# A change to a kernel

A Trainium2 kernel in raw Bass. Each change is traced through the code before it is run; then its result is given, and at the end why.

## The inputs

From the reference program:

~~~python
D_MODEL = 1024
BATCH = 1
SEQ = 512
DEPTH = 2
N_MIXERS = 2
N_LAYERS_A = (DEPTH + 1) // 2
N_LAYERS_B = DEPTH // 2
PLE_DIM = 256
CONV_A_WIDTH = 3
D_RNN = D_MODEL
LRU_BLOCK = 256
N_LRU_BLOCKS = D_RNN // LRU_BLOCK
CONV_B_WIDTH = 4
RG_C = 8.0
N_GROUPS = 4
EXPERTS_PER_GROUP = 8
N_EXPERTS = N_GROUPS * EXPERTS_PER_GROUP
TOP_K = 2
D_EXPERT = 512
ROUTE_BLOCK = 128
EPS = 1e-6
DEPTH_2 = 1
HEAD_DIM = 64
MIX_WIDTH = D_MODEL
NSA_WIDTH = MIX_WIDTH // 2
DSA_WIDTH = MIX_WIDTH - NSA_WIDTH
NSA_HEADS = NSA_WIDTH // HEAD_DIM
NSA_KV_HEADS = 2
NSA_KV_W = NSA_KV_HEADS * HEAD_DIM
DSA_HEADS = DSA_WIDTH // HEAD_DIM
DSA_KV_HEADS = 2
DSA_KV_W = DSA_KV_HEADS * HEAD_DIM
IDX_HEADS = 4
IDX_DIM = 64
CMP_BLOCK = 32
CMP_STRIDE = 16
CMP_HIDDEN = 256
SEL_BLOCK = 64
SEL_TOPN = 16
WINDOW = 512
DSA_TOPK_MAX = 256
ROPE_THETA = 10000.0
Q_BLOCK = 128
SEL_Q_BLOCK = 64
NEG = -1e30
FORCE = 1e6
ATTN_SCALE = HEAD_DIM ** -0.5
IN_COLS = sum(IN_WIDTHS)
_drawn_inputs = setup_inputs
def setup_inputs(seed=0):
    out = dict(first_inputs(seed))
    for name, value in second_inputs(seed + 1).items():
        if name != "x":
            out[name + "_2"] = value
    return out
def setup_inputs(seed=0):
    import zlib
    import numpy as np
    out = dict(_drawn_inputs(seed))
    spreads = {}
    factors = {'b_rgate_b': 8.0,
     'b_igate_b': 8.0,
     'b_router_group': 5.059,
     'norm_ple': 3.431,
     'b_ple_gate': 8.0,
     'norm_gain_2': 8.0,
     'nsa_q_gain_2': 8.0,
     'nsa_kc_gain_2': 32.721,
     'nsa_ks_gain_2': 8.0,
     'nsa_kw_gain_2': 8.0,
     'cmp_pe_k_2': 8.0,
     'cmp_k_b1_2': 31.984,
     'cmp_pe_v_2': 16.018,
     'cmp_v_b1_2': 64.0,
     'dsa_q_gain_2': 8.0,
     'dsa_k_gain_2': 8.0}
    for name, (base, spread) in spreads.items():
        noise = np.random.default_rng([zlib.crc32(name.encode()), seed]).standard_normal(out[name].shape)
        drawn = base * np.exp(spread * noise) if base else spread * noise
        out[name] = __import__('jax').numpy.asarray(drawn.astype(out[name].dtype))
    for name, factor in factors.items():
        out[name] = (out[name] * factor).astype(out[name].dtype)
    return out
~~~

## The kernel

This version passes the check below. Parts that the changes do not touch are left out, as marked.

~~~python
from contextlib import ExitStack
import numpy as np
import concourse.bass as bass
from concourse import mybir
ALU = mybir.AluOpType
ACT = mybir.ActivationFunctionType
F32 = mybir.dt.float32
I32 = mybir.dt.int32
X = mybir.AxisListType.X
P = 128
S_ = 512
D = 1024
NT = S_ // P
KT = D // P
NE = 32
CAP = 48
NOVF = (2 * S_) // CAP
NB = NE + NOVF
RING = 5
UNIT = 4096
# ... lines 21 to 23 left out
NCMP = 31
AR = 23600
# ... lines 26 to 32 stand in the diff
]
OFF = {}
# ... lines 35 to 51 left out
    def did(self, inst):
        inst.then_inc(self.sem, 1)
        self.n += 1
    def wait(self):
        self.eng.wait_ge(self.sem, self.n)
class Unit:
    def __init__(self, slot, ap, src, landed, freed, before):
        self.slot, self.ap, self.src, self.landed, self.freed, self.before = slot, ap, src, landed, freed, before
def build(nc, t_):
    ctx = ExitStack()
    with ctx:
        S = Sems(nc, ctx)
        def sb(name, shape, dt=F32):
            return ctx.enter_context(nc.sbuf_tensor(name, shape, dt))
        def dram(name, shape, dt=F32):
# ... lines 67 to 77 left out
        idx = sb("idx", [P, NB], I32)
        banks = [ctx.enter_context(nc.psum_tensor(f"ps{i}", [P, 512], F32)) for i in range(8)]
# ... lines 80 to 87 stand in the diff
            return S[name], per * l + v
        dve_steps = []
        def steps(dve):
            if not dve_steps:
                dve_steps.append(Steps(dve, S["dve_step"]))
            return dve_steps[0]
        def cs(name):
            a, b = OFF[name]
            return cst[:, a:b]
# ... lines 97 to 105 left out
        ident = cs("ident")
        ones = cs("ones")
# ... lines 108 to 112 left out
        def plan(key, src, width, *freed, slots=RING):
            s = min(range(slots), key=lambda q: last[q][0] if q in last else -1)
            before = last[s][1].freed if s in last else ()
            if s >= RING and key[1] == 1 and s in last and last[s][1].key[1] == 0:
                before = before + (("b_y", 8),)
            loads = sum(1 for u in planned if u.slot == s and u.src is not None) + (src is not None)
            u = Unit(s, SLOTS[s][:, 0:width], src, 16 * loads, freed, before)
            u.key = key
            units[key] = u
            last[s] = (len(planned), u)
            planned.append(u)
        W = t_["wall"]
        wat = iter(range(W.shape[0]))
        wp_src, spare_freed = {}, {}
        def plan_moe(l):
# ... lines 128 to 136 left out
            for c in range(2):
                plan(("ple", l, c), W[next(wat)], UNIT, ("pg", 8 * l + 7 + c))
        for q in range(2):
# ... lines 140 to 146 stand in the diff
        plan(("gates", 0), W[next(wat)], UNIT, ("b_gm", 16))
        plan("b_scratch", None, UNIT, ("b_y", 8))
        plan(("b", 2), W[next(wat)], UNIT, ("b_mm", 12))
# ... lines 150 to 156 stand in the diff
            plan(("at", g_), W[next(wat)][:, 0:8 * w_], 8 * w_, ("at_mm", 4 * c + 4))
        for kv in range(2):
# ... lines 159 to 167 left out
        def sp_load(sp, key):
# ... lines 169 to 171 left out
            sp.dma_start(u.ap, u.src).then_inc(S[f"ring{u.slot}"], 16)
        def pe_unit(pe, key):
            pe.wait_ge(S[f"ring{units[key].slot}"], units[key].landed)
# ... lines 175 to 184 stand in the diff
        }
        PIECES = [(0, 0), (0, 1), (1, 0), (1, 1), (0, 2), (1, 2), (0, 3), (1, 3)]
        PLE_DONE = [PIECES.index((1, i)) + 1 for i in range(NT)]
        diag = gbuf[:, 1, 6 * P:8 * P].rearrange("p (a b) -> p a b", a=2)
        def row_no(n, i):
            return 4 * n + i if n < 6 else 24 + 2 * i + n - 6
        def tn(n):
            return n if n < 6 else 6
# ... lines 193 to 208 left out
            dve.tensor_scalar(rs, rs, 1.0 / D, EPS, ALU.mult, ALU.add).then_inc(S["n_dve"], 1)
# ... lines 210 to 216 left out
            dve.scalar_tensor_tensor(row_dst(n, i), h[:, i, :], rs, gbuf[:, n % 2, :], ALU.mult, ALU.mult).then_inc(S["n_dve"], 1)
        def pe_trans(pe, n, i):
            t = 4 * tn(n) + i
            src = row_dst(n, i)
            turn = diag[:, i % 2, :]
            if n in (1, 2, 4, 5):
                name, v = NORMS[n][3](i)
                pe.wait_ge(S[name], v)
            else:
                pe.wait_ge(S["n_dve"], 3 * row_no(n, i) + 3)
            for hf in range(2):
                b = 4 + (2 * t + hf) % 4
                if t >= 2:
                    pe.wait_ge(S["n_evd"] if hf else S["n_eva"], t - 1)
                for k in range(4):
                    kk = 4 * hf + k
                    if n in (3, 7):
                        mm = pe.matmul(banks[b][:, k * P:(k + 1) * P], src[:, kk * P:(kk + 1) * P], turn, start=True, stop=True)
                    else:
                        mm = pe.transpose(banks[b][:, k * P:(k + 1) * P], src[:, kk * P:(kk + 1) * P], ident)
                mm.then_inc(S["n_pe"], 1)
# ... lines 238 to 244 left out
            dve.tensor_copy(xT[:, 4:8, i * P:(i + 1) * P], banks[4 + (2 * t + 1) % 4][:].rearrange("p (k c) -> p k c", k=4)).then_inc(S["n_evd"], 1)
        def gain_cols(n):
            l = n // 4 if n in (1, 4) else n // 5
            return cs("gffn" if n in (1, 4) else "gple")[:, 8 * l:8 * l + 8]
        def row_scale(n, i):
            k = row_no(n, i) % 8
            return rsb[:, k:k + 1]
        def dve_scale(dve, n, i):
            k = row_no(n, i)
            rs = rsb[:, k % 8:k % 8 + 1]
            dve.wait_ge(S["n_act"], 2 * k + 1)
            dve.tensor_scalar(rs, rs, 1.0 / D, EPS, ALU.mult, ALU.add).then_inc(S["n_dve"], 1)
            dve.wait_ge(S["n_act"], 2 * k + 2)
            dve.reciprocal(rs, rs).then_inc(S["n_dve"], 2)
        def dve_gain_trans(dve, n, i):
            t = 4 * tn(n) + i
            for hf in range(2):
                g = gain_cols(n)[:, 4 * hf:4 * hf + 4]
                dve.wait_ge(S["n_pe"], 2 * t + 1 + hf)
                dve.tensor_tensor(xT[:, 4 * hf:4 * hf + 4, i * P:(i + 1) * P], banks[4 + (2 * t + hf) % 4][:].rearrange("p (k c) -> p k c", k=4),
                                  g.unsqueeze(2).broadcast_to([P, 4, P]), ALU.mult).then_inc(S["n_evd" if hf else "n_eva"], 1)
# ... lines 266 to 269 left out
            dve.tensor_scalar(rs, rs, 1.0 / D, EPS, ALU.mult, ALU.add).then_inc(S["n_dve"], 1)
# ... lines 271 to 275 left out
            dve.tensor_scalar(diag[:, i % 2, :], ident, rs, None, ALU.mult).then_inc(S["n_dve"], 1)
        def act_gain(act, n, i):
            t = 4 * tn(n) + i
            g = cs("gmix")[:, 8 * (n // 7):8 * (n // 7) + 8]
            act.wait_ge(S["n_pe"], 2 * t + 1)
            for k in range(4):
                o = act.activation(xT[:, k, i * P:(i + 1) * P], banks[4 + 2 * t % 4][:, k * P:(k + 1) * P], ACT.Copy, scale=g[:, k:k + 1])
            o.then_inc(S["n_eva"], 1)
        def dve_gain(dve, n, i):
            t = 4 * tn(n) + i
            g = cs("gmix")[:, 8 * (n // 7) + 4:8 * (n // 7) + 8]
            dve.wait_ge(S["n_pe"], 2 * t + 2)
            dve.tensor_tensor(xT[:, 4:8, i * P:(i + 1) * P], banks[4 + (2 * t + 1) % 4][:].rearrange("p (k c) -> p k c", k=4),
                              g.unsqueeze(2).broadcast_to([P, 4, P]), ALU.mult).then_inc(S["n_evd"], 1)
        def pe_xT(pe, n, i):
            pe.wait_ge(S["n_eva"], 4 * tn(n) + i + 1)
            pe.wait_ge(S["n_evd"], 4 * tn(n) + i + 1)
        def pool_gain(pool, n):
# ... lines 294 to 300 stand in the diff
            sp.dma_start(gbuf[:, 0, :], t_["rows"][0:1, :].broadcast_to([P, D])).then_inc(S["g0"], 16)
            sp.dma_start(cst[:], t_["cst"]).then_inc(S["cst"], 16)
# ... lines 303 to 355 left out
        gT = ar(4096, KT, 512)
# ... lines 357 to 391 left out
        def dve_mixer_a(dve):
# ... lines 393 to 396 left out
            for c in range(8):
# ... lines 398 to 405 left out
                dve.wait_ge(S["a_u1"], c + 1)
                for z in range(2):
# ... lines 408 to 468 stand in the diff
                            ("mm", 4), ("mo", 4), ("pm", 4), ("po", 4),
                            ("cmpb", NOVF, 32), ("eo", NOVF), ("one_s", 8, CAP), ("one_b", 8, NB), ("t0", 4, 2), ("t1", 4, 2)):
            RT[name] = ar(at, *dims)
# ... lines 472 to 553 stand in the diff
            def TT(out, a, b_, op):
                st.did(dve.tensor_tensor(out, a, b_, op))
            def RD(out, a, op):
                st.did(dve.tensor_reduce(out, a, X, op))
# ... lines 558 to 561 left out
                    st.did(dve.tensor_scalar(out, a, s1, s2, op, op2))
            rk, cnt = RT["rc"][:, 0:128], RT["rc"][:, 128:160]
# ... lines 564 to 570 stand in the diff
            TT(RT["q2"], RT["q2"], RT["sg"], ALU.mult)
            st.wait()
# ... lines 573 to 605 left out
            TS(qm, q, -1.0, ALU.add, s2=0.0, op2=ALU.max)
            st.wait()
# ... lines 608 to 614 stand in the diff
                st.wait()
                RD(sr, mp, ALU.add)
# ... lines 617 to 621 left out
                for m, p_, w_, at0, op, edge in (("mm", "pm", "wm", 0, ALU.is_lt, NE - 2.5), ("mo", "po", "wo", 8, ALU.is_gt, NE - 0.5)):
# ... lines 623 to 631 left out
                    TT(RT[w_][:, 4 * r:4 * r + 4], wt[:, 4 * r:4 * r + 4], RT[m], ALU.mult)
                    st.wait()
# ... lines 634 to 640 stand in the diff
            TT(RT["cmpb"], cum.unsqueeze(1).broadcast_to([P, NOVF, 32]), cs("iotab").unsqueeze(2).broadcast_to([P, NOVF, 32]), ALU.is_le)
# ... lines 642 to 647 left out
            dve.tensor_copy(ovf_i[l][:, NOVF:NOVF + 1], cum[:, 31:32]).then_inc(S["ovf"], 1)
            for r in range(2):
                yield
                sr, br_ = RT[f"sr{r}"], RT[f"br{r}"]
                for i in range(NT):
                    st.did(dve.tensor_scalar(RT["one_s"][:, 4 * r + i, :], cs("iotas")[:, 0:CAP], sr[:, i:i + 1], None, ALU.is_equal))
                    o = dve.tensor_scalar(RT["one_b"][:, 4 * r + i, :], cs("iotas")[:, 0:NB], br_[:, i:i + 1], cs("tok")[:, i:i + 1], ALU.is_equal, ALU.mult)
                    o.then_inc(S["hot"], 1)
# ... lines 656 to 658 left out
            dve.tensor_copy(idx[0:CAP, :], banks[7][0:CAP, 0:NB]).then_inc(S["ix"], 1)
        xeT = ar(0, 2, KT, 4 * CAP)
        sl, hh, hT, yy = ar(3072, 2, 512), ar(4096, 2, 512), ar(5120, 2, 4 * CAP), ar(5504, 2, 1024)
        selw = ar(7552, NT, P)
# ... lines 663 to 672 left out
        def y_rows(e_, half):
            rows = slice(64, 64 + CAP) if e_ == NE - 1 else slice(0, CAP)
# ... lines 675 to 715 stand in the diff
        def act_gu(act, l, e_):
            act.wait_ge(*M("gu", l, e_ + 1))
            if e_ >= 2:
                act.wait_ge(*M("hh", l, e_ - 1))
            act.activation(sl[0:CAP, e_ % 2, :], banks[0][0:CAP, :], ACT.Silu).then_inc(S["sl"], 1)
        def dve_gu(dve, l, e_):
            dve.wait_ge(*M("sl", l, e_ + 1))
            if e_ >= 2:
                dve.wait_ge(*M("ht", l, e_ - 1))
            dve.tensor_tensor(hh[0:CAP, e_ % 2, :], sl[0:CAP, e_ % 2, :], banks[1][64:64 + CAP, :], ALU.mult).then_inc(S["hh"], 1)
        def pe_ht(pe, l, e_):
            pe.wait_ge(*M("hh", l, e_ + 1))
            if e_ >= 1:
                pe.wait_ge(*M("hTc", l, e_))
# ... lines 730 to 758 left out
            dve.tensor_copy(y_rows(e_, 1), banks[3][64:64 + CAP, :]).then_inc(S["yb"], 1)
        def pe_pp(pe, l, g):
            i, c = divmod(g, 2)
            if g == 0:
                pe.wait_ge(*M("ix", l, 1))
                pe.wait_ge(*M("pT", l, 16))
                pe.wait_ge(*M("wp", l, 16))
            else:
                pe.wait_ge(*M("ppc", l, g))
            for k in range(2):
                mm = pe.matmul(banks[7][:], pT[:, k, i * P:(i + 1) * P], wp[:, k, 512 * c:512 * c + 512], start=(k == 0), stop=(k == 1))
            mm.then_inc(S["pp"], 1)
        def act_pp(act, l, g):
            i, c = divmod(g, 2)
            act.wait_ge(*M("pp", l, g + 1))
# ... lines 774 to 785 stand in the diff
            pe.wait_ge(*M("tw", l, 1))
            pe.wait_ge(*M("ppc", l, 8))
            for i in range(NT):
                mm = pe.transpose(banks[7][:, i * P:(i + 1) * P], selw[:, i, :], ident)
            mm.then_inc(S["tt"], 1)
        def act_turn(act, l):
            act.wait_ge(*M("tt", l, 1))
            act.activation(RT["turned"], banks[7][:], ACT.Copy).then_inc(S["ttc"], 1)
        def overflow_blocks(e, l):
            e.wait_ge(*M("ovf", l, 1))
            return e.value_load(ovf_i[l][0:1, NOVF:NOVF + 1], min_val=0, max_val=NOVF)
        def sp_moe(sp, l):
# ... lines 798 to 803 left out
                    nv = overflow_blocks(sp, l)
# ... lines 805 to 815 stand in the diff
                    pe_xt(pe, l, e_ // 4 + 1, e_ % 4)
                if e_ == 7:
                    pe.wait_ge(*M("hot", l, 8))
                    for m in range(8):
                        mm = pe.matmul(banks[7][0:CAP, 0:NB], RT["one_s"][:, m, :], RT["one_b"][:, m, :], start=(m == 0), stop=(m == 7))
                    mm.then_inc(S["ixmm"], 1)
# ... lines 822 to 830 left out
        def act_moe(act, l):
            act_router(act, l)
            for e_ in range(NE):
# ... lines 834 to 842 stand in the diff
                    nv = overflow_blocks(act, l)
# ... lines 844 to 847 left out
            return nv
# ... lines 849 to 860 stand in the diff
                    dve_xt(dve, l, e_ // 4 + 1, e_ % 4)
# ... lines 862 to 897 left out
        def dve_rows_back(dve, l, i):
            wm = RT["wm"]
# ... lines 900 to 905 left out
                dve.scalar_tensor_tensor(h[:, i, :], yg[2 * i + r], wm[:, 4 * r + i:4 * r + i + 1], h[:, i, :], ALU.mult, ALU.add).then_inc(S["cmb"], 1)
# ... lines 907 to 955 left out
        def pe_ovf(pe, l, nv):
            def block(k_):
                ovf_begin(pe, l, k_)
                pe.wait_ge(S[f"o_dve{l}"], 6 * k_ + 3)
                for q_ in range(2):
                    for k in range(4):
                        kk = q_ * 4 + k
# ... lines 963 to 1025 left out
                        dve.scalar_tensor_tensor(h[:, i, :], og[2 * (i % 2) + r], RT["wo"][:, 4 * r + i:4 * r + i + 1], h[:, i, :], ALU.mult, ALU.add).then_inc(S[f"o_h{l}"], 1)
# ... lines 1027 to 1033 left out
        def pe_ple(pe, l, n, nxt):
# ... lines 1035 to 1067 left out
            gate(4)
            pe_trans(pe, nxt, 0)
# ... lines 1070 to 1077 stand in the diff
                act.activation(p_sg[:, g % 4, :], p_sg[:, g % 4, :], ACT.Sigmoid).then_inc(S["sg"], 1)
            def rows(i):
# ... lines 1080 to 1093 left out
            act_gain(act, nxt, 0)
            sigmoid(5)
# ... lines 1096 to 1104 stand in the diff
            def add_last(i):
                for c in range(2):
                    hc = h[:, i, 512 * c:512 * c + 512]
                    dve.wait_ge(*M("cmb", l, 2 * i + 2))
                    dve.wait_ge(*M("tmm", l, i + 1))
                    dve.tensor_tensor(hc, hc, banks[c][:], ALU.add).then_inc(S["tadd"], 1)
            def scaled(g):
                c, i = PIECES[g]
                dve.wait_ge(*M("pg", l, g + 1))
                dve.wait_ge(S["n_dve"], 3 * row_no(n, i) + 3)
                if g >= 4:
                    dve.wait_ge(*M("ple_h", l, g - 3))
                dve.scalar_tensor_tensor(p_sg[:, g % 4, :], banks[2 + g % 2][:], row_scale(n, i), plb[:, 512 * c:512 * c + 512], ALU.mult, ALU.add).then_inc(S["pl_t"], 1)
            def added(g):
                c, i = PIECES[g]
                hc = h[:, i, 512 * c:512 * c + 512]
                dve.wait_ge(*M("sg", l, g + 1))
                st.did(dve.tensor_tensor(p_sg[:, g % 4, :], p_sg[:, g % 4, :], PP[:, i, 512 * c:512 * c + 512], ALU.mult))
                st.wait()
                dve.tensor_tensor(hc, hc, p_sg[:, g % 4, :], ALU.add).then_inc(S["ple_h"], 1)
# ... lines 1125 to 1160 left out
            added(5)
            dve_gain(dve, nxt, 1)
# ... lines 1163 to 1171 stand in the diff
        uc = ar(8192, KT, 512)
# ... lines 1173 to 1181 left out
        def pe_project(pe, q, at=0):
            w = w8(("b", q))
            pe_unit(pe, ("b", q))
            for c4 in range(at, 4):
                p_ = 4 * q + c4
# ... lines 1187 to 1322 left out
                pool.tensor_tensor(yT[:, c, :], yT[:, c, :], hs[:, c, :], ALU.mult).then_inc(S["b_y"], 1)
# ... lines 1324 to 1355 left out
        c1 = ar(Wk + 1344, 8, 32)
# ... lines 1357 to 1361 left out
        def dve_rope(dve, st, src, dst, nh, cos, sin, tmp, rows):
# ... lines 1363 to 1366 left out
            s1, s2, d1, d2, u1, u2 = half(src, 0), half(src, 1), half(dst, 0), half(dst, 1), half(tmp, 0), half(tmp, 1)
# ... lines 1368 to 1449 left out
        def act_at_transposes(act, name, i):
            n = 4 * GNO[name] + i
            for t, b0, m in batches(n):
                act.wait_ge(S["at_tp"], t + 1)
                src = banks[2 + t % 2][:, 0:m * P]
                if name == "kc":
                    src = src.rearrange("p (v g b j r) -> p v g b j r", v=2, g=2, b=8, j=8)
# ... lines 1457 to 1464 left out
        def act_attention_in(act):
            norms = 0
            for c, (name, width) in enumerate(GROUPS):
                for i in range(NT):
# ... lines 1469 to 1472 left out
                    ps = banks[n % 2]
# ... lines 1474 to 1499 left out
        def dve_kc(dve, i):
            n = 4 * GNO["kc"] + i
            (t, b0, m), = batches(n)
            src = banks[2 + t % 2][:].rearrange("p (v g b j r) -> p v g b j r", v=2, g=2, b=8, j=8)
# ... lines 1504 to 1644 left out
        def dve_z(dve, topk):
# ... lines 1646 to 1650 left out
            for kv in range(2):
                dve.wait_ge(S["sd_h"], kv + 1)
                ps = banks[4 + kv][:, 0:256].rearrange("p (m c) -> p m c", m=2)
# ... lines 1654 to 1836 left out
        def dve_out_unit(dve, n):
            _, i, c = UN[n]
            hc = h[:, i, 512 * c:512 * c + 512]
# ... lines 1840 to 2048 left out
def _shape_tables():
    f = np.float32
    tb = {}
# ... lines 2052 to 2062 left out
    tb["cos"], tb["sin"] = np.cos(ang).reshape(P, -1), np.sin(ang).reshape(P, -1)
    ca = np.zeros((P, 32), f)
# ... lines 2065 to 2071 stand in the diff
    tb["bd"] = (p // 32 == np.arange(4)[None, :]).astype(f)
    tb["tok"] = np.arange(S_).reshape(NT, P).T.astype(f)
    return tb
def kernel(**inputs):
# ... lines 2076 to 2078 left out
    tb = _shape_tables()
# ... lines 2080 to 2087 left out
    rb = []
    for l in range(2):
        rw = np.concatenate([v["w_router_group"][l], v["w_router_expert"][l]], axis=1)
# ... lines 2091 to 2143 left out
    t_ = {k: nc.dram_tensor(f"in_{k}", a.shape, mybir.dt.from_np(a.dtype), kind="ExternalInput").ap() for k, a in arrays.items()}
    t_["out"] = nc.dram_tensor("out_0", (S_, D), F32, kind="ExternalOutput").ap()
# ... lines 2146 to 2148 left out
~~~

## The check

Each version is built for the chip and then run in the instruction-level simulator with its race detector on. The run must end, and the outputs must be finite and agree with the reference within bounds. A version can fail by a data race, a semaphore race, a deadlock, NaN or inf, wrong values, a read of memory that it has not written, or a refusal by the build. The simulator fills memory that was never written with NaN and refuses most reads of bytes that still belong to an earlier tile.

## Change 1, to the kernel above

~~~diff
--- before.py
+++ after.py
@@ -26,7 +26,7 @@
 CST = [
     ("ident", 128), ("tri", 128), ("strip", 512), ("ones", 128), ("cmpadd", 4 * NCMP), ("cmpmul", 4 * NCMP),
     ("cos", 4 * 32), ("sin", 4 * 32), ("ccos", 32), ("csin", 32),
-    ("rev4", 4), ("rev8", 8), ("iota32", NE), ("iotab", NOVF), ("tok", NT), ("iotas", 64),
+    ("rev4", 4), ("rev32", NE), ("iota32", NE), ("iotab", NOVF), ("tok", NT), ("iotas", 64),
     ("conva", 24), ("convb", 32), ("cbias", 8), ("br", 16), ("bi", 16), ("lam", 16),
     ("kb1", 2), ("vb1", 2), ("kpe", 16), ("vpe", 16), ("kw2", 128), ("vw2", 128),
     ("rw0", 8 * 36), ("rw1", 8 * 36), ("rb", 2 * 36), ("bd", 4), ("gple", 16), ("gffn", 16), ("gmix", 16),
@@ -80,8 +80,8 @@
         xs_d = [dram(f"xs_d{l}", [S_, D]) for l in range(2)]
         y_d = [dram(f"y_d{l}", [CAP * (NE - 2), D]) for l in range(2)]
         yo_d = [dram(f"yo_d{l}", [CAP * NOVF, D]) for l in range(2)]
-        LAYER = dict(gu=NE, sl=NE, hh=NE, ht=NE, hTc=NE, dn=NE, ya=NE, yb=NE, xt=NE, xtc=NE, sel=NE // 4, pp=8, ppc=8, cmb=8, pg=8, pl_t=8, sg=8,
-                     ple_h=8, r_mm=4, r_oh=1, r_cnt=1, r_eg=1, r_exp=2, r_d2=1, hot=8, ixmm=1, ix=1, ovf=1, tw=1, tt=1, ttc=1, tmm=4, tadd=8,
+        LAYER = dict(gu=NE, sl=NE, hh=NE, ht=NE, hTc=NE, dn=NE, ya=NE, yb=NE, xt=NE + 2, xtc=NE + 2, sel=NE // 4 + NT, pp=8, ppc=8, cmb=8, pg=8, pl_t=8, sg=8,
+                     ple_h=8, r_mm=4, r_lg=4, r_oh=4, r_cum=3, r_cnt=5, r_eg=1, r_exp=2, r_d2=1, hot=8, ixmm=1, ix=1, ovf=1, tw=1, tt=1, ttc=1, tmm=4, tadd=8,
                      xs=16 * NT, yg=16, ys=16 * (NE - 2) // 2, pT=16, plb=16, wp=16)
         def M(name, l, v):
             per = LAYER[name] if name in LAYER else LAYER[name.rsplit("_", 1)[0]]
@@ -140,7 +140,7 @@
             for m in range(3):
                 plan(("a", q, m), W[next(wat)], UNIT, ("a_mm", 3 * (4 * q + 3) + m + 1))
         for c in range(2):
-            plan(("out", 0, c), W[next(wat)], UNIT, ("op_mm", 4 * c + 4))
+            plan(("out", 0, c), W[next(wat)], UNIT, ("op_mm", 7 + c))
         plan_moe(0)
         for q in range(2):
             plan(("b", q), W[next(wat)], UNIT, ("b_mm", 4 * q + 4))
@@ -150,7 +150,7 @@
         plan(("gates", 1), W[next(wat)], UNIT, ("b_gm", 32))
         plan(("b", 3), W[next(wat)], UNIT, ("b_mm", 16))
         for c in range(2):
-            plan(("out", 1, c), W[next(wat)], UNIT, ("op_mm", 8 + 4 * c + 4))
+            plan(("out", 1, c), W[next(wat)], UNIT, ("op_mm", 8 + 7 + c))
         plan_moe(1)
         GROUPS = [("qi", 320), ("kc", 284), ("qn", 512), ("qd", 512), ("ks", 384), ("v", 384)]
         for c, (g_, w_) in enumerate(GROUPS):
@@ -175,10 +175,10 @@
         xT = ar(0, KT, 512)
         NORMS = {
             0: (8192, 2, 10240, lambda i: (f"x{i}", 16)),
-            1: (None, 0, 14384, lambda i: ("op_add", 4 + i + 1)),
+            1: (None, 0, 14384, lambda i: ("op_add", 2 * i + 2)),
             2: (None, 0, 15408, lambda i: ("tadd", 2 * i + 2)),
             3: (None, 0, 15408, lambda i: ("ple_h", PLE_DONE[i])),
-            4: (None, 0, 14384, lambda i: ("op_add", 8 + 4 + i + 1)),
+            4: (None, 0, 14384, lambda i: ("op_add", 8 + 2 * i + 2)),
             5: (None, 0, 15408, lambda i: ("tadd", 8 + 2 * i + 2)),
             6: (None, 0, 15408, lambda i: ("ple_h", 8 + PLE_DONE[i])),
             7: (None, 0, 15408, lambda i: ("n_dve", 3 * (24 + 2 * i) + 3)),
@@ -294,7 +294,7 @@
             pool.dma_start(gbuf[:, n % 2, :], t_["rows"][n:n + 1, :].broadcast_to([P, D])).then_inc(S[f"g{n}"], 16)
         def pool_rows_out(pool, l, n):
             for i in range(NT):
-                pool.wait_ge(S["op_add"], 8 * l + 4 + i + 1)
+                pool.wait_ge(S["op_add"], 8 * l + 2 * i + 2)
                 pool.dma_start(xs_d[l][i * P:(i + 1) * P, :], h[:, i, :]).then_inc(S["xs"], 16)
         def sp_start(sp):
             sp.dma_start(h[:, 0, :], t_["x"][0:P, :]).then_inc(S["x0"], 16)
@@ -408,61 +408,188 @@
                     st.did(dve.scalar_tensor_tensor(a_u[:, j, :], a_v[:, j, 1 + z:513 + z], ca[:, c, 1 + z:2 + z], a_u[:, j, :], ALU.mult, ALU.add))
                     st.wait()
                 dve.tensor_tensor(gT[:, c, :], a_u[:, j, :], banks[3 * c % 6][:], ALU.mult).then_inc(S["a_gT"], 1)
-        def pe_logits(pe, k, n, i):
+        def turn_half(pe, n, i, hf):
+            t = 4 * tn(n) + i
+            pe.wait_ge(S["op_add"], 8 * (n // 4) + 2 * i + hf + 1)
+            pe.wait_ge(S["n_evd"] if hf else S["n_eva"], t)
+            for k in range(4):
+                kk = 4 * hf + k
+                mm = pe.transpose(banks[2 + hf][:, k * P:(k + 1) * P], h[:, i, kk * P:(kk + 1) * P], ident)
+            mm.then_inc(S["n_pe"], 1)
+        def dve_gain_half(dve, n, i, hf):
+            t = 4 * tn(n) + i
+            g = gain_cols(n)[:, 4 * hf:4 * hf + 4]
+            dve.wait_ge(S["n_pe"], 2 * t + 1 + hf)
+            dve.tensor_tensor(xT[:, 4 * hf:4 * hf + 4, i * P:(i + 1) * P], banks[2 + hf][:].rearrange("p (k c) -> p k c", k=4),
+                              g.unsqueeze(2).broadcast_to([P, 4, P]), ALU.mult).then_inc(S["n_evd" if hf else "n_eva"], 1)
+        def pe_logits(pe, k, n, i, halves):
             rw = cs(f"rw{k}").rearrange("p (k e) -> p k e", k=KT)
-            pe_xT(pe, n, i)
+            t = 4 * tn(n) + i
+            for hf in halves:
+                pe.wait_ge(S["n_evd" if hf else "n_eva"], t + 1)
+                if hf == 0 and i >= 1:
+                    pe.wait_ge(*M("r_lg", k, i))
+                for kk in range(4 * hf, 4 * hf + 4):
+                    mm = pe.matmul(banks[4][:, 0:36], xT[:, kk, i * P:(i + 1) * P], rw[:, kk, :], start=(kk == 0), stop=(kk == KT - 1))
+            if 1 in halves:
+                mm.then_inc(S["r_mm"], 1)
+        def pe_ranks(pe, l, i):
+            o = banks[5][:, 32 * i:32 * i + 32]
+            if i >= 1:
+                if i >= 2:
+                    pe.wait_ge(*M("r_cum", l, i - 1))
+                else:
+                    pe.wait_ge(*M("r_oh", l, 1))
+                mm = pe.matmul(o, ones, RT["ohs"][:, i - 1, :] if i >= 2 else RT["oh"][:, 0, :], start=True, stop=(i == NT))
+            if i < NT:
+                pe.wait_ge(*M("r_oh", l, i + 1))
+                mm = pe.matmul(o, cs("tri"), RT["oh"][:, i, :], start=(i == 0), stop=True)
+            mm.then_inc(S["r_cnt"], 1)
+        def pe_first_pair(pe, l, i):
+            pe.wait_ge(*M("sel", l, i + 1))
             for kk in range(KT):
-                mm = pe.matmul(banks[i][:, 0:36], xT[:, kk, i * P:(i + 1) * P], rw[:, kk, :], start=(kk == 0), stop=(kk == KT - 1))
-            mm.then_inc(S["r_mm"], 1)
+                mm = pe.matmul(banks[6 + kk // 4][:, kk % 4 * 2 * CAP:(kk % 4 + 1) * 2 * CAP], h[:, i, kk * P:(kk + 1) * P], RT["selp"][:, i, :],
+                               start=(i == 0 and kk % 4 == 0), stop=(i == NT - 1 and kk % 4 == 3))
+                if i == NT - 1 and kk % 4 == 3:
+                    mm.then_inc(S["xt"], 1)
         def pe_out(pe, k, n):
-            src = gT
-            pe.wait_ge(S["b_y"] if k else S["a_gT"], 8)
-            for c in range(2):
+            def product(i, c):
                 pe_unit(pe, ("out", k, c))
                 w = w8(("out", k, c))
-                for i in range(NT):
-                    g = 4 * c + i
-                    if g >= 4:
-                        pe.wait_ge(S["op_add"], 8 * k + g - 3)
-                    for kk in range(KT):
-                        mm = pe.matmul(banks[g % 4][:], src[:, kk, i * P:(i + 1) * P], w[:, kk, :], start=(kk == 0), stop=(kk == KT - 1))
-                    mm.then_inc(S["op_mm"], 1)
-                    if c == 1 and i >= 2:
-                        pe_logits(pe, k, n, i - 2)
-                    if c == 1 and i >= 1:
-                        pe_trans(pe, n, i - 1)
-            pe_logits(pe, k, n, NT - 2)
-            pe_trans(pe, n, NT - 1)
-            pe_logits(pe, k, n, NT - 1)
-        def dve_logits(dve, k, n, i):
+                if i >= 1:
+                    pe.wait_ge(S["op_add"], 8 * k + 2 * i + c - 1)
+                for kk in range(KT):
+                    mm = pe.matmul(banks[c][:], gT[:, kk, i * P:(i + 1) * P], w[:, kk, :], start=(kk == 0), stop=(kk == KT - 1))
+                mm.then_inc(S["op_mm"], 1)
+            pe.wait_ge(S["b_y"] if k else S["a_gT"], 8)
+            product(0, 0)
+            product(0, 1)
+            turn_half(pe, n, 0, 0)
+            product(1, 0)
+            turn_half(pe, n, 0, 1)
+            pe_logits(pe, k, n, 0, (0, 1))
+            turn_half(pe, n, 1, 0)
+            product(1, 1)
+            pe_ranks(pe, k, 0)
+            product(2, 0)
+            turn_half(pe, n, 1, 1)
+            pe_logits(pe, k, n, 1, (0, 1))
+            turn_half(pe, n, 2, 0)
+            product(2, 1)
+            pe_ranks(pe, k, 1)
+            pe_first_pair(pe, k, 0)
+            product(3, 0)
+            turn_half(pe, n, 2, 1)
+            pe_logits(pe, k, n, 2, (0, 1))
+            turn_half(pe, n, 3, 0)
+            product(3, 1)
+            pe_first_pair(pe, k, 1)
+            pe_logits(pe, k, n, 3, (0,))
+            turn_half(pe, n, 3, 1)
+            pe_ranks(pe, k, 2)
+            pe_logits(pe, k, n, 3, (1,))
+            pe_first_pair(pe, k, 2)
+            pe_ranks(pe, k, 3)
+            pe_first_pair(pe, k, 3)
+            pe_ranks(pe, k, 4)
+        def dve_out(dve, k, n):
+            st = steps(dve)
             rb = cs("rb")[:, k * 36:(k + 1) * 36]
-            dve.wait_ge(*M("r_mm", k, i + 1))
-            dve.wait_ge(S["n_dve"], 3 * row_no(n, i) + 3)
-            steps(dve).did(dve.scalar_tensor_tensor(lg[:, i, :], banks[i][:, 0:36], row_scale(n, i), rb, ALU.mult, ALU.add))
-        def dve_out(dve, k, n):
-            for c in range(2):
-                for i in range(NT):
-                    g = 4 * c + i
-                    hc = h[:, i, 512 * c:512 * c + 512]
-                    dve.wait_ge(S["op_mm"], 8 * k + g + 1)
-                    dve.tensor_tensor(hc, hc, banks[g % 4][:], ALU.add).then_inc(S["op_add"], 1)
-                    if c == 1 and i >= 1:
-                        dve_gain_trans(dve, n, i - 1)
-                        dve_scale(dve, n, i - 1)
-                    if c == 1 and i >= 3:
-                        dve_logits(dve, k, n, i - 3)
-            dve_gain_trans(dve, n, NT - 1)
-            dve_scale(dve, n, NT - 1)
-            for i in range(1, NT):
-                dve_logits(dve, k, n, i)
+            def added(i, c):
+                hc = h[:, i, 512 * c:512 * c + 512]
+                dve.wait_ge(S["op_mm"], 8 * k + 2 * i + c + 1)
+                dve.tensor_tensor(hc, hc, banks[c][:], ALU.add).then_inc(S["op_add"], 1)
+            def logits(i):
+                dve_scale(dve, n, i)
+                dve.wait_ge(*M("r_mm", k, i + 1))
+                dve.wait_ge(S["n_dve"], 3 * row_no(n, i) + 3)
+                dve.scalar_tensor_tensor(lg[:, i, :], banks[4][:, 0:36], row_scale(n, i), rb, ALU.mult, ALU.add).then_inc(S["r_lg"], 1)
+            def route(i):
+                G, L = lg[:, i, 0:4], lg[:, i, 4:36]
+                dve.wait_ge(*M("r_lg", k, i + 1))
+                gm, g1 = RT["gm"][:, i:i + 1], RT["g1"][:, i:i + 1]
+                cand, msk, ml, cd = RT["cand"][:, i, :], RT["msk"][:, i, :], RT["ml"][:, i, :], RT["cd"][:, i, :]
+                st.did(dve.tensor_reduce(gm, G, X, ALU.max))
+                st.wait()
+                st.did(dve.scalar_tensor_tensor(cand, G, gm, cs("rev4"), ALU.is_equal, ALU.mult))
+                st.wait()
+                st.did(dve.tensor_reduce(g1, cand, X, ALU.max))
+                st.wait()
+                st.did(dve.tensor_scalar(msk, cs("rev4"), g1, -1e38, ALU.not_equal, ALU.mult))
+                st.wait()
+                st.did(dve.tensor_tensor(ml.rearrange("p (g e) -> p g e", g=4), L.rearrange("p (g e) -> p g e", g=4),
+                                         msk.unsqueeze(2).broadcast_to([P, 4, 8]), ALU.add))
+                for r in range(2):
+                    m, i1 = RT[f"m{r}"][:, i:i + 1], RT[f"i{r}"][:, i:i + 1]
+                    OHr = RT[f"OH{r}"][:, i, :]
+                    st.wait()
+                    st.did(dve.tensor_reduce(m, ml, X, ALU.max))
+                    st.wait()
+                    st.did(dve.scalar_tensor_tensor(cd, ml, m, cs("rev32"), ALU.is_equal, ALU.mult))
+                    st.wait()
+                    st.did(dve.tensor_reduce(i1, cd, X, ALU.max))
+                    st.wait()
+                    st.did(dve.tensor_scalar(OHr, cs("rev32"), i1, None, ALU.is_equal))
+                    if r == 0:
+                        st.wait()
+                        st.did(dve.scalar_tensor_tensor(ml, OHr, -2e38, ml, ALU.mult, ALU.add))
+                st.wait()
+                dve.tensor_tensor(RT["oh"][:, i, :], RT["OH0"][:, i, :], RT["OH1"][:, i, :], ALU.add).then_inc(S["r_oh"], 1)
+            def sums(i):
+                dve.wait_ge(*M("r_oh", k, i + 1))
+                if i >= 2:
+                    dve.wait_ge(*M("r_cum", k, i - 1))
+                dve.tensor_tensor(RT["ohs"][:, i, :], RT["oh"][:, 0, :] if i == 1 else RT["ohs"][:, i - 1, :], RT["oh"][:, i, :], ALU.add).then_inc(S["r_cum"], 1)
+            def places(i):
+                dve.wait_ge(*M("r_cnt", k, i + 1))
+                st.did(dve.scalar_tensor_tensor(RT["place"][:, i, :], banks[5][:, 32 * i:32 * i + 32], 1.0, RT["oh"][:, i, :], ALU.add, ALU.mult))
+                st.wait()
+                for z in range(2):
+                    o = dve.tensor_scalar(RT["selp"][:, i, z * CAP:(z + 1) * CAP], cs("iotas")[:, 1:1 + CAP], RT["place"][:, i, z:z + 1], row_scale(n, i), ALU.is_equal, ALU.mult)
+                o.then_inc(S["sel"], 1)
+            added(0, 0)
+            added(0, 1)
+            dve_gain_half(dve, n, 0, 0)
+            added(1, 0)
+            dve_gain_half(dve, n, 0, 1)
+            logits(0)
+            dve_gain_half(dve, n, 1, 0)
+            route(0)
+            added(1, 1)
+            added(2, 0)
+            places(0)
+            dve_gain_half(dve, n, 1, 1)
+            logits(1)
+            dve_gain_half(dve, n, 2, 0)
+            route(1)
+            sums(1)
+            added(2, 1)
+            added(3, 0)
+            places(1)
+            dve_gain_half(dve, n, 2, 1)
+            logits(2)
+            dve_gain_half(dve, n, 3, 0)
+            route(2)
+            sums(2)
+            added(3, 1)
+            dve_gain_half(dve, n, 3, 1)
+            places(2)
+            logits(3)
+            route(3)
+            places(3)
+            sums(3)
+            for q in range(2):
+                dve.wait_ge(*M("xt", k, q + 1))
+                dve.tensor_tensor(xeT[:, 0, 4 * q:4 * q + 4, 0:2 * CAP], banks[6 + q][:, 0:8 * CAP].rearrange("p (k c) -> p k c", k=4),
+                                  gain_cols(n)[:, 4 * q:4 * q + 4].unsqueeze(2).broadcast_to([P, 4, 2 * CAP]), ALU.mult).then_inc(S["xtc"], 1)
         def act_out(act, k, n):
             for i in range(NT):
                 act_rows(act, n, i)
         RT = {}
         at = 10288
-        for name, *dims in (("lg", NT, 36), ("gm", 4), ("eg", 4, 4), ("cand", 4, 4), ("g1", 4), ("ohg", 4, 4), ("ml", 4, 4, 8), ("ls", 4, 8),
-                            ("m0", 4), ("c0", 4, 8), ("i0", 4), ("o0", 4, 8), ("m1", 4), ("c1", 4, 8), ("i1", 4), ("o1", 4, 8),
-                            ("OH0", 4, 4, 8), ("OH1", 4, 4, 8), ("oh", 5, 4, 8), ("rc", 160),
+        for name, *dims in (("lg", NT, 36), ("gm", 4), ("eg", 4, 4), ("cand", 4, 4), ("g1", 4), ("msk", 4, 4), ("ml", 4, 32), ("cd", 4, 32),
+                            ("m0", 4), ("i0", 4), ("m1", 4), ("i1", 4),
+                            ("OH0", 4, 32), ("OH1", 4, 32), ("oh", 4, 32), ("ohs", 4, 32), ("rc", 160),
                             ("sg", 4), ("d2", 4), ("q2", 4), ("nx", 32), ("tmp32", 32), ("cum", 32), ("base", 32),
                             ("q", 128), ("ex", 4, 32), ("tq", 128), ("sf", 4, 32), ("bf", 128), ("qm", 128),
                             ("mp0", 4, 32), ("sr0", 4), ("br0", 4), ("pr0", 4), ("mp1", 4, 32), ("sr1", 4), ("br1", 4), ("pr1", 4),
@@ -472,82 +599,27 @@
             at += int(np.prod(dims))
         assert at <= 14384, at
         at = 7552
-        for name, *dims in (("sel", 2 * NT, 4 * CAP), ("place", 4, 32), ("turned", NT * P), ("wt", 8), ("wm", 8), ("wo", 8), ("wt2", 4, 2)):
+        for name, *dims in (("sel", 2 * NT, 4 * CAP), ("place", 4, 32), ("turned", NT * P), ("wt", 8), ("wm", 8), ("wo", 8), ("wt2", 4, 2), ("selp", NT, 2 * CAP)):
             RT[name] = ar(at, *dims)
             at += int(np.prod(dims))
         assert at <= 10288, at
         lg = RT["lg"]
         def flat(a):
-            return a.rearrange("p a b -> p (a b)") if len(a.shape) == 3 else a.rearrange("p a b c -> p (a b c)")
-        def pe_router(pe, l):
-            ohf = RT["oh"].rearrange("p t g e -> p t (g e)")
-            o = banks[1][:, 0:160].rearrange("p (t e) -> p t e", t=5)
-            pe.wait_ge(*M("r_oh", l, 1))
-            pe.matmul(o, cs("tri"), ohf, start=True, stop=False)
-            for j in range(NT):
-                mm = pe.matmul(o[:, j + 1:5, :], ones, ohf[:, j, :].unsqueeze(1).broadcast_to([P, 4 - j, 32]), start=False, stop=(j == NT - 1))
-            mm.then_inc(S["r_cnt"], 1)
+            return a.rearrange("p a b -> p (a b)")
         def act_router(act, l):
             act.wait_ge(*M("r_eg", l, 1))
             act.activation(RT["eg"], RT["eg"], ACT.Exp).then_inc(S["r_exp"], 1)
+            act.wait_ge(*M("r_d2", l, 1))
+            act.activation(RT["d2"], RT["d2"], ACT.Exp).then_inc(S["r_exp"], 1)
         def dve_router(dve, l):
             st = steps(dve)
-            def TT(out, a, b_, op):
-                st.did(dve.tensor_tensor(out, a, b_, op))
-            def RD(out, a, op):
-                st.did(dve.tensor_reduce(out, a, X, op))
-            G = lg[:, :, 0:4]
-            L = lg[:, :, 4:36].rearrange("p t (g e) -> p t g e", g=4)
-            rev4 = cs("rev4").unsqueeze(1).broadcast_to([P, 4, 4])
-            rev8 = cs("rev8").unsqueeze(1).broadcast_to([P, 4, 8])
+            dve.tensor_tensor(RT["eg"], lg[:, :, 0:4], RT["gm"].unsqueeze(2).broadcast_to([P, 4, 4]), ALU.subtract).then_inc(S["r_eg"], 1)
+            dve.tensor_tensor(RT["d2"], RT["m1"], RT["m0"], ALU.subtract).then_inc(S["r_d2"], 1)
+            dve.wait_ge(*M("r_cnt", l, 5))
+            st.did(dve.tensor_copy(RT["rc"], banks[5][:, 0:160]))
             if l == 0:
                 dve.wait_ge(S["cy"], 32)
-            st.did(dve.memset(RT["oh"][:, 4, :, :], 0.0))
             st.did(dve.memset(yy[:, 0, :], 0.0))
-            st.wait()
-            RD(RT["gm"], G, ALU.max)
-            st.wait()
-            TT(RT["eg"], G, RT["gm"].unsqueeze(2).broadcast_to([P, 4, 4]), ALU.subtract)
-            st.wait()
-            dve.tensor_scalar(RT["cand"], RT["eg"], 0.0, None, ALU.is_equal).then_inc(S["r_eg"], 1)
-            dve.wait_ge(*M("r_eg", l, 1))
-            TT(RT["cand"], RT["cand"], rev4, ALU.mult)
-            st.wait()
-            RD(RT["g1"], RT["cand"], ALU.max)
-            st.wait()
-            TT(RT["ohg"], rev4, RT["g1"].unsqueeze(2).broadcast_to([P, 4, 4]), ALU.is_equal)
-            st.wait()
-            ohgb = RT["ohg"].unsqueeze(3).broadcast_to([P, 4, 4, 8])
-            TT(RT["ml"], L, ohgb, ALU.mult)
-            st.wait()
-            ls = RT["ls"]
-            RD(ls, RT["ml"].rearrange("p t g e -> p t e g"), ALU.add)
-            for r in range(2):
-                m, c8, i1, oh = RT[f"m{r}"], RT[f"c{r}"], RT[f"i{r}"], RT[f"o{r}"]
-                st.wait()
-                RD(m, ls, ALU.max)
-                st.wait()
-                TT(c8, ls, m.unsqueeze(2).broadcast_to([P, 4, 8]), ALU.is_equal)
-                st.wait()
-                TT(c8, c8, rev8, ALU.mult)
-                st.wait()
-                RD(i1, c8, ALU.max)
-                st.wait()
-                TT(oh, rev8, i1.unsqueeze(2).broadcast_to([P, 4, 8]), ALU.is_equal)
-                st.wait()
-                if r == 0:
-                    st.did(dve.scalar_tensor_tensor(ls, oh, -1e38, ls, ALU.mult, ALU.add))
-            for r in range(2):
-                TT(RT[f"OH{r}"], ohgb, RT[f"o{r}"].unsqueeze(2).broadcast_to([P, 4, 4, 8]), ALU.mult)
-            st.wait()
-            dve.tensor_tensor(RT["oh"][:, 0:4, :, :], RT["OH0"], RT["OH1"], ALU.add).then_inc(S["r_oh"], 1)
-            dve.wait_ge(*M("r_cnt", l, 1))
-            st.did(dve.tensor_copy(RT["rc"], banks[1][:, 0:160]))
-            st.wait()
-            ps = flat(RT["place"])
-            st.did(dve.scalar_tensor_tensor(ps, RT["rc"][:, 0:128], 1.0, flat(RT["oh"])[:, 0:128], ALU.add, ALU.mult))
-            st.wait()
-            st.did(dve.tensor_scalar(ps, ps, -1.0, None, ALU.add))
             st.wait()
         def dve_places(dve, l):
             st = steps(dve)
@@ -564,7 +636,6 @@
             wt = RT["wt"]
             dve.wait_ge(*M("r_exp", l, 1))
             RD(RT["sg"], RT["eg"], ALU.add)
-            dve.tensor_tensor(RT["d2"], RT["m1"], RT["m0"], ALU.subtract).then_inc(S["r_d2"], 1)
             dve.wait_ge(*M("r_exp", l, 2))
             TS(RT["q2"], RT["d2"], 1.0, ALU.add)
             st.wait()
@@ -608,7 +679,7 @@
             TT(bf, qm, flat(ex), ALU.add)
             for r in range(2):
                 yield
-                OHr = RT[f"OH{r}"].rearrange("p t g e -> p t (g e)")
+                OHr = RT[f"OH{r}"]
                 mp, sr, br_, pr = (RT[f"{x}{r}"] for x in ("mp", "sr", "br", "pr"))
                 st.wait()
                 TT(mp, OHr, RT["sf"], ALU.mult)
@@ -634,7 +705,7 @@
                     st.did(dve.tensor_copy(posi[l][:, at0 + 4 * r:at0 + 4 * r + 4], RT[p_]))
                     st.wait()
             for r in range(2):
-                TT(RT[f"t{r}"], RT[f"OH{r}"].rearrange("p t g e -> p t (g e)")[:, :, NE - 2:NE],
+                TT(RT[f"t{r}"], RT[f"OH{r}"][:, :, NE - 2:NE],
                    wt[:, 4 * r:4 * r + 4].unsqueeze(2).broadcast_to([P, 4, 2]), ALU.mult)
             st.wait()
             TT(RT["wt2"], RT["t0"], RT["t1"], ALU.add)
@@ -675,41 +746,45 @@
             return yy[rows, e_ % 2 if e_ < NE - 2 else 0, 512 * half:512 * half + 512]
         def dve_sel(dve, l, p_):
             if p_ >= 2:
-                dve.wait_ge(*M("xt", l, 4 * (p_ - 2) + 4))
+                dve.wait_ge(*M("xt", l, 4 * (p_ - 2) + 6))
             for i in range(NT):
-                for z in range(4):
-                    o = dve.tensor_scalar(RT["sel"][:, NT * (p_ % 2) + i, z * CAP:(z + 1) * CAP], cs("iotas")[:, 0:CAP],
+                for z in range(2 if p_ == 0 else 0, 4):
+                    o = dve.tensor_scalar(RT["sel"][:, NT * (p_ % 2) + i, z * CAP:(z + 1) * CAP], cs("iotas")[:, 1:1 + CAP],
                                           RT["place"][:, i, 4 * p_ + z:4 * p_ + z + 1], row_scale(1 + 3 * l, i), ALU.is_equal, ALU.mult)
             o.then_inc(S["sel"], 1)
         def pe_xt(pe, l, p_, q_):
             t = 4 * p_ + q_
-            pe.wait_ge(*M("sel", l, p_ + 1))
+            z0 = 2 * CAP if p_ == 0 else 0
+            pe.wait_ge(*M("sel", l, NT + p_ + 1))
             if t >= 2:
-                pe.wait_ge(*M("xtc", l, t - 1))
+                pe.wait_ge(*M("xtc", l, t + 1))
             for k in range(2):
                 kk = 2 * q_ + k
                 for i in range(NT):
-                    mm = pe.matmul(banks[4 + t % 2][:, k * 4 * CAP:(k + 1) * 4 * CAP], h[:, i, kk * P:(kk + 1) * P], RT["sel"][:, NT * (p_ % 2) + i, :],
+                    mm = pe.matmul(banks[4 + t % 2][:, k * 4 * CAP + z0:(k + 1) * 4 * CAP], h[:, i, kk * P:(kk + 1) * P], RT["sel"][:, NT * (p_ % 2) + i, z0:],
                                    start=(i == 0), stop=(i == NT - 1))
             mm.then_inc(S["xt"], 1)
         def dve_xt(dve, l, p_, q_):
             t = 4 * p_ + q_
+            z0 = 2 * CAP if p_ == 0 else 0
             g = gain_cols(1 + 3 * l)[:, 2 * q_:2 * q_ + 2]
-            dve.wait_ge(*M("xt", l, t + 1))
+            dve.wait_ge(*M("xt", l, t + 3))
             if p_ >= 2:
                 dve.wait_ge(*M("gu", l, 4 * (p_ - 2) + 4))
-            dve.tensor_tensor(xeT[:, p_ % 2, 2 * q_:2 * q_ + 2, :], banks[4 + t % 2][:, 0:8 * CAP].rearrange("p (k c) -> p k c", k=2),
-                              g.unsqueeze(2).broadcast_to([P, 2, 4 * CAP]), ALU.mult).then_inc(S["xtc"], 1)
+            dve.tensor_tensor(xeT[:, p_ % 2, 2 * q_:2 * q_ + 2, z0:], banks[4 + t % 2][:, 0:8 * CAP].rearrange("p (k c) -> p k c", k=2)[:, :, z0:],
+                              g.unsqueeze(2).broadcast_to([P, 2, 4 * CAP - z0]), ALU.mult).then_inc(S["xtc"], 1)
         def pe_gu(pe, l, e_):
             outs = [banks[0][0:CAP, :], banks[1][64:64 + CAP, :]]
             ws = [w8(("gate", l, e_)), w8(("up", l, e_))]
             pe_unit(pe, ("gate", l, e_))
             pe_unit(pe, ("up", l, e_))
-            pe.wait_ge(*M("xtc", l, 4 * (e_ // 4) + 4))
+            pe.wait_ge(*M("xtc", l, 1 if e_ < 2 else 4 * (e_ // 4) + 6))
             if e_ >= 1:
                 pe.wait_ge(*M("sl", l, e_))
                 pe.wait_ge(*M("hh", l, e_))
             for k in range(KT):
+                if k == 4 and e_ < 2:
+                    pe.wait_ge(*M("xtc", l, 2))
                 for m in range(2):
                     mm = pe.matmul(outs[m], xeT[:, e_ // 4 % 2, k, e_ % 4 * CAP:(e_ % 4 + 1) * CAP], ws[m][:, k, :], start=(k == 0), stop=(k == KT - 1))
             mm.then_inc(S["gu"], 1)
@@ -774,12 +849,12 @@
             act.activation(PP[:, i, 512 * c:512 * c + 512], banks[7][:], ACT.Copy).then_inc(S["ppc"], 1)
         def dve_turn(dve, l):
             st = steps(dve)
-            dve.wait_ge(*M("xt", l, NE))
+            dve.wait_ge(*M("xt", l, NE + 2))
             st.did(dve.memset(selw, 0.0))
             st.wait()
             for i in range(NT):
                 for z in range(2):
-                    o = dve.tensor_scalar(selw[:, i, 64 * z:64 * z + CAP], cs("iotas")[:, 0:CAP], RT["place"][:, i, NE - 2 + z:NE - 1 + z],
+                    o = dve.tensor_scalar(selw[:, i, 64 * z:64 * z + CAP], cs("iotas")[:, 1:1 + CAP], RT["place"][:, i, NE - 2 + z:NE - 1 + z],
                                           RT["wt2"][:, i, z:z + 1], ALU.is_equal, ALU.mult)
             o.then_inc(S["tw"], 1)
         def pe_turn_back(pe, l):
@@ -805,11 +880,11 @@
             sp_load(sp, ("down", l, NE - 1))
             return nv
         def pe_moe(pe, l):
-            pe_router(pe, l)
-            for q in range(4):
-                pe_xt(pe, l, 0, q)
             for e_ in range(NE):
                 pe_gu(pe, l, e_)
+                if e_ < 2:
+                    pe_xt(pe, l, 0, 2 * e_)
+                    pe_xt(pe, l, 0, 2 * e_ + 1)
                 if e_ >= 1:
                     pe_down(pe, l, e_ - 1)
                 if e_ // 4 + 1 < NE // 4:
@@ -834,9 +909,6 @@
                 act_gu(act, l, e_)
                 if e_ >= 1:
                     act_down(act, l, e_ - 1)
-                if e_ == 0:
-                    act.wait_ge(*M("r_d2", l, 1))
-                    act.activation(RT["d2"], RT["d2"], ACT.Exp).then_inc(S["r_exp"], 1)
                 if PP_AT <= e_ < PP_AT + 8:
                     act_pp(act, l, e_ - PP_AT)
                 if e_ == PP_AT:
@@ -849,12 +921,13 @@
         def dve_moe(dve, l):
             dve_router(dve, l)
             dve_sel(dve, l, 0)
-            for q in range(4):
-                dve_xt(dve, l, 0, q)
             dve_sel(dve, l, 1)
             places = dve_places(dve, l)
             for e_ in range(NE):
                 dve_gu(dve, l, e_)
+                if e_ < 2:
+                    dve_xt(dve, l, 0, 2 * e_)
+                    dve_xt(dve, l, 0, 2 * e_ + 1)
                 if e_ >= 1:
                     dve_down(dve, l, e_ - 1)
                 if e_ // 4 + 1 < NE // 4:
@@ -1070,8 +1143,11 @@
             gate(5)
             pe_trans(pe, nxt, 1)
             gate(6)
+            if l == 0:
+                pe_trans(pe, nxt, 2)
             gate(7)
-            pe_trans(pe, nxt, 2)
+            if l == 1:
+                pe_trans(pe, nxt, 2)
         def act_ple(act, l, n, nxt):
             def sigmoid(g):
                 act.wait_ge(*M("pl_t", l, g + 1))
@@ -1096,9 +1172,12 @@
             rows(2)
             act_gain(act, nxt, 1)
             sigmoid(6)
+            if l == 0:
+                act_gain(act, nxt, 2)
             sigmoid(7)
+            if l == 1:
+                act_gain(act, nxt, 2)
             rows(3)
-            act_gain(act, nxt, 2)
             act_gain(act, nxt, 3)
         def dve_ple(dve, l, n, nxt):
             st = steps(dve)
@@ -1163,9 +1242,12 @@
             rows(2)
             scaled(6)
             added(6)
+            if l == 0:
+                dve_gain(dve, nxt, 2)
             scaled(7)
             added(7)
-            dve_gain(dve, nxt, 2)
+            if l == 1:
+                dve_gain(dve, nxt, 2)
             rows(3)
             dve_gain(dve, nxt, 3)
         yT = ar(4096, KT, 512)
@@ -2065,7 +2147,7 @@
     ca[:NCMP] = (np.arange(NCMP) * 16 + 31).astype(f)[:, None] * inv[None, :]
     tb["ccos"], tb["csin"] = np.cos(ca), np.sin(ca)
     tb["rev4"] = np.tile(np.arange(4, 0, -1).astype(f), (P, 1))
-    tb["rev8"] = np.tile(np.arange(8, 0, -1).astype(f), (P, 1))
+    tb["rev32"] = np.tile(np.arange(NE, 0, -1).astype(f), (P, 1))
     tb["iota32"] = np.tile(np.arange(NE).astype(f), (P, 1))
     tb["iotab"] = np.tile(np.arange(NOVF).astype(f), (P, 1))
     tb["iotas"] = np.tile(np.arange(64).astype(f), (P, 1))
~~~

### Trace

1. The diff in order.
 - CST: `rev8` becomes `rev32`, 32 columns.
 - LAYER: `xt`/`xtc` become NE+2, `sel` NE/4+NT; `r_lg`, `r_cum` are new; `r_oh` 4, `r_cnt` 5.
 - Plan and NORMS: out units free at `op_mm` 7+c; `op_add` now runs row-major (2i+c+1), in the norm and `pool_rows_out` waits too.
 - `pe_out`/`dve_out`: products in banks 0-1, half transposes in 2-3, logits in 4, ranks in 5, first expert pair in 6-7; routing done per row tile.
 - RT layout: `msk`, `cd`, `ohs`, `selp` are new.
 - Router: only `eg`, `d2`, the `rc` copy and a memset remain; both Exps move to `act_router`.
 - `place` is 1-based, compared with `iotas[:, 1:1+CAP]`.
 - `pe_xt`/`dve_xt`/`pe_gu`: `xt`/`xtc` counts shifted by two, except in `pe_gu` for e_ < 2; pair 0 handles columns 96 and up only.
 - MoE loops: the pair-0 calls move inside the expert loop, at e_ = 0 and 1.
 - PLE: transpose 2 moves earlier for l = 0.

2. Space. First RT block: lg..g1 184, msk..ohs 800, rc 160, sg/d2/q2 12, nx..base 128, q..qm 768, mp..pr 280, mm..po 16, cmpb 672, eo 21, one_s 384, one_b 424, t0/t1 16: total 3865 words. 10288 + 3865 = 14153, under 14384. Second: 1536+128+512+24+8+384 = 2592, and 7552+2592 = 10144, under 10288. Both asserts hold.

3. Can `pe_out` and `dve_out` lock? PE: products (0,0), (0,1), then turn(0,0) needing `op_add` 1, product(1,0) needing 1, turn(0,1) needing 2. DVE: added(0,0), added(0,1), gain(0,0), added(1,0), gain(0,1), logits(0), each served by a PE step already issued. Middle: PE `pe_ranks(1)` needs `r_oh` 2 from route(1), and route(1) needs logits(1) and its `r_mm` 2, issued earlier on PE. `pe_first_pair(0)` needs `sel` 1 from places(0), which stands before route(1). Last: turn(3,1) needs `op_add` 8; added(3,1) needs product(3,1), issued before it; places(2) needs `r_cnt` 3 from ranks(2), which needs `r_cum` 1 and `r_oh` 3, both ahead on DVE. No cycle here.

4. Does PE write bank 5 while DVE reads it in `places`? ranks(2) starts after only `r_cum` 1, and sums(1) precedes places(1). The preceding turn(3,1), however, waits for added(3,1), which stands behind places(1) and its `st.wait()`. ranks(3) follows `pe_first_pair(2)`, which waits on `sel` 3 from places(2). ranks(4) waits on `r_cum` 3, after places(3). Ordered each time.

5. Written bits in banks 6-7: `start` is set only at i == 0, kk%4 == 0. The Trainium skill's PSUM page says that this clears the bits of the whole bank, so the other three column blocks overwrite on first touch and add afterwards. Columns reach 384 of 512. Bank 4's logits group is evacuated under `r_lg` before reuse; the split of row 3 into halves keeps one group open with no other start in bank 4.

6. Routing values: masked logits sit near -1e38, and the chosen one falls to about -2e38, so nothing overflows and the second maximum stays inside the group. `rev32` runs 32..1, so ties pick the lowest index. `place` is zero where not routed and matches no entry of 1..48. Dependent steps carry `st.wait()`.

7. Is xT clobbered by `xeT[:, 0, ...]` at address 0? The evacuation waits on `xt`, incremented in `pe_first_pair(3)`, after the last `pe_logits` on PE, whose matmuls complete in program order. This closes.

8. Pair counts: `xtc` holds 2 after `dve_out` and `xt` holds 2. `pe_gu(0)` needs `xtc` 1, then 2 at k == 4: met. `pe_xt` waits `if t >= 2: pe.wait_ge(*M("xtc", l, t + 1))`; this formula assumes that tiles come in the order t = 0, 1, 2, 3, 4. Does the new loop keep that order?

9. PE at e_ = 0: `pe_gu(0)`; then `pe_xt(pe, l, 0, 2 * e_)` with t = 0 and `2 * e_ + 1` with t = 1, neither with an `xtc` wait; `sel` 5 comes from `dve_sel(0)`. `xt` becomes 4. The down branch is skipped. Then `if e_ // 4 + 1 < NE // 4` is 1 < 8, and its body, `pe_xt(pe, l, e_ // 4 + 1, e_ % 4)`, is p_ = 1, q_ = 0, t = 4. It waits for `sel` 6, met by `dve_sel(1)`, and for `xtc` >= 5.

10. DVE at e_ = 0: `dve_gu(0)` passes once `sl` 1 arrives from ACT; `dve_xt` t = 0 waits for `xt` 3 and t = 1 for `xt` 4, both met. `xtc` becomes 4. Next is `dve_xt(dve, l, e_ // 4 + 1, e_ % 4)`, t = 4, which waits for `xt` >= t + 3 = 7.

11. Can anything lift either count? `xtc` is at 4 and PE needs 5. The only `xtc` incrementers are the `dve_out` evacuation (already spent) and `dve_xt`, whose next call is the blocked t = 4. `xt` is at 4 and DVE needs 7; its only incrementers are `pe_first_pair` (spent) and `pe_xt`, whose next call is the blocked t = 4. Tiles t = 2 and 3 come only at e_ = 1, after t = 4 on both queues. In layer 0 M adds no offset, so the numbers stand. Each engine waits for the other.

12. Was the removed order safe? It ran all four pair-0 tiles before the expert loop, so t = 4 came fifth; the new order 0, 1, 4, 2, 3, 5 breaks the counting.

13. Remaining places. `dve_sel` at p_ = 2 waits for `xt` 6, which covers pair 0 only if its four tiles come before t = 4; `dve_turn` waits for 34, which agrees with the total. `act_router` gets `r_eg` and `r_d2` before any wait on `r_exp`. In PLE, the three engines move tile 2 together between pieces 6 and 7. No earlier failure shows.

14. Weighing: the routing and bank reuse in `pe_out` hold by the lines quoted. The first expert of layer 0 is expected to stop on every schedule, PE at `xtc` 5 and DVE at `xt` 7. The forecast is a deadlock.

Verdict before the run: it deadlocks (chance of passing: 3 in 100).

### Result

The version deadlocked.

~~~text
DeadlockException: Deadlock detected!
simulate(): machine quiescent with 56 timeline(s) still parked — deadlock:
  core 0 I-10416: parked on SemWait { wait: SyncWait { sync_type: semaphore, id: 152, ant_name: Some("xt"), wait_mode: sem_ge_imm, wait_value: Some(7), wait_reg: None }, receive_overhead_ns: 7 }
  core 0 I-14519: parked on SemWait { wait: SyncWait { sync_type: semaphore, id: 155, ant_name: Some("ht"), wait_mode: sem_ge_imm, wait_value: Some(1), wait_reg: None }, receive_overhead_ns: 8 }
[cut]
~~~

## Trying a fix

Steps 9 to 11 found it. The parked `xt` wait for 7 is `dve_xt` at t = 4; PE's `xtc` wait for 5 is not in the printed part. With the waits kept as they are, a repair must issue t = 2 and 3 before t = 4, on both queues, leaving every count consistent.

~~~diff
--- before.py
+++ after.py
@@ -883,7 +883,7 @@
             for e_ in range(NE):
                 pe_gu(pe, l, e_)
-                if e_ < 2:
-                    pe_xt(pe, l, 0, 2 * e_)
-                    pe_xt(pe, l, 0, 2 * e_ + 1)
+                if e_ == 0:
+                    for q in range(4):
+                        pe_xt(pe, l, 0, q)
                 if e_ >= 1:
                     pe_down(pe, l, e_ - 1)
@@ -926,7 +926,7 @@
             for e_ in range(NE):
                 dve_gu(dve, l, e_)
-                if e_ < 2:
-                    dve_xt(dve, l, 0, 2 * e_)
-                    dve_xt(dve, l, 0, 2 * e_ + 1)
+                if e_ == 0:
+                    for q in range(4):
+                        dve_xt(dve, l, 0, q)
                 if e_ >= 1:
                     dve_down(dve, l, e_ - 1)
~~~

After `pe_gu(0)` and `dve_gu(0)` the tiles run 0, 1, 2, 3, 4. Tile 2 waits for `xtc` 3, tile 3 for 4, tile 4 for 5, each supplied by an earlier `dve_xt`; the `xt` waits run 3 to 7. `pe_gu(2)` then finds `xtc` 6. The columns written start at 96, outside what experts 0 and 1 read. The remaining risk is a race or wrong value in the unprinted loop parts or the long rewritten routing, which this deadlock may have hidden. Chance of passing: 84 in 100.

The patched version passed the check.

The run confirms that the simulator's check passes with all four pair-0 tiles ahead of t = 4, and that the deadlock hid no further failure there; the patched version was not run on a chip. The patch cures the fault. It gives up the placing of tiles 2 and 3 behind `pe_gu(1)` and `dve_gu(1)`, while the rest of the change stays. Its two hunks were tested together.

## Why change 1 failed

The waits `pe.wait_ge(*M("xtc", l, t + 1))` and `dve.wait_ge(*M("xt", l, t + 3))` are computed from the tile number t = 4·p_ + q_, so they hold only where the tiles run in order of t. The kernel before the change used the same kind of count, but ran all four pair-0 tiles before the expert loop. By the code, the same waits would stop a chip too (not run).

The trace in hindsight. The forecast was right. Steps 8 to 11 decided it, and they hold. Recounted, one remark is false: in step 1 only the `d2` Exp moves to `act_router`, since the `eg` Exp was already there; nothing later rests on it. The totals of 3865 and 2592 words in step 2 hold, as does the order 0, 1, 4, 2, 3, 5 in step 12. The patched version, which keeps the rest of the change, also bears out the no-failure closings of steps 3 to 7 under this check. Step 13's PLE remark rests partly on left-out lines.

To carry over. When a change alters the issue order of tiles whose waits are computed from a tile number, as by moving them into a loop that already issues later tiles, list the new issue order on both engines and recount each wait against the increments issued before it.
